# A change to a kernel

A Trainium2 kernel in raw Bass. Each change is traced through the code before it is run; then its result is given, and at the end why.

## The inputs

From the reference program:

~~~python
D_MODEL = 1024
BATCH = 1
SEQ = 256
DEPTH = 1
NSA_HEADS = 8
NSA_KV_HEADS = 2
NSA_HEAD_DIM = 64
CMP_BLOCK = 32
CMP_STRIDE = 16
CMP_HIDDEN = 256
SEL_BLOCK = 64
SEL_TOPK = 8
WINDOW = 512
Q_BLOCK = 64
FORCE_BONUS = 1e4
GLA_HEADS = 4
GLA_KEY_DIM = 64
GLA_VAL_DIM = 128
GLA_CHUNK = 64
GLA_GATE_RANK = 16
GLA_TAU = 16.0
ROPE_THETA = 500000.0
ROPE_DIM = NSA_HEAD_DIM // 4
N_EXPERTS = 32
TOP_K = 4
D_FF = 1024
SWIGLU_LIMIT = 7.0
SWIGLU_ALPHA = 1.702
EXPERT_BLOCK = 256
EPS = 1e-6
NEG_INF = -1e30
NSA_WIDTH = NSA_HEADS * NSA_HEAD_DIM
NSA_KV_WIDTH = NSA_KV_HEADS * NSA_HEAD_DIM
GLA_KEY_WIDTH = GLA_HEADS * GLA_KEY_DIM
GLA_WIDTH = GLA_HEADS * GLA_VAL_DIM
IN_SIZES = (NSA_WIDTH, NSA_KV_WIDTH, NSA_KV_WIDTH, NSA_KV_WIDTH, NSA_KV_WIDTH, NSA_KV_WIDTH, NSA_KV_WIDTH,
            NSA_HEADS * 3, GLA_KEY_WIDTH, GLA_KEY_WIDTH, GLA_WIDTH, GLA_GATE_RANK, GLA_WIDTH)
IN_WIDTH = sum(IN_SIZES)
kernel_name = 'hybrid_nsa_gla_moe_block'
~~~

The reference program's inputs, by name, type and shape:

~~~text
x: float32 [1, 256, 1024]
positions: int32 [1, 256]
norm1_g: float32 [1, 1024]
w_in: float32 [1, 1024, 2856]
nsa_q_norm_g: float32 [1, 64]
nsa_k_norm_g: float32 [1, 3, 64]
cmp_pos_k: float32 [1, 32, 64]
cmp_w1_k: float32 [1, 2048, 256]
cmp_w2_k: float32 [1, 256, 64]
cmp_pos_v: float32 [1, 32, 64]
cmp_w1_v: float32 [1, 2048, 256]
cmp_w2_v: float32 [1, 256, 64]
gla_w_gate: float32 [1, 16, 256]
gla_b_gate: float32 [1, 256]
gla_norm_g: float32 [1, 128]
w_out: float32 [1, 1024, 1024]
norm2_g: float32 [1, 1024]
w_router: float32 [1, 1024, 32]
b_router: float32 [1, 32]
w_gate_up: float32 [1, 32, 1024, 2048]
b_gate_up: float32 [1, 32, 2048]
w_down: float32 [1, 32, 1024, 1024]
b_down: float32 [1, 32, 1024]
~~~

## The kernel

This version passes the check below. Parts that the changes do not touch are left out, as marked.

~~~python
import math
import numpy as np
import concourse.bass as bass
from concourse import mybir
from contextlib import ExitStack
F32 = mybir.dt.float32
I32 = mybir.dt.int32
ALU = mybir.AluOpType
ACT = mybir.ActivationFunctionType
AX = mybir.AxisListType
P = 128
S, D = 256, 1024
NT = S // P
DK = D // P
DH = 64
# ... lines 16 to 21 left out
GH, DV, CH = 4, 128, 64
RANK = 16
GTAU = 16.0
E, TOPK, FF = 32, 4, 1024
CAP = 64
ROUNDS = S // CAP
# ... lines 28 to 30 left out
THETA, RD = 500000.0, 16
# ... lines 32 to 43 left out
UP_PIECES, DN_PIECES = 4, 2
UP_K, DN_K = DK // UP_PIECES, DK // DN_PIECES
PROJ_BANKS = [4, 5, 6, 7, 4, 5, 6, 7, 6, 7, 6, 7]
UNITS = [(0, 0, 0), (1, 0, 0), (0, 1, 0), (0, 1, 1), (1, 1, 0), (1, 1, 1)]
# ... lines 48 to 60 left out
def decoder_layer(nc, x, positions, norm1_g, w_in, nsa_q_norm_g, nsa_k_norm_g, cmp_pos_k, cmp_w1_k, cmp_w2_k,
# ... lines 62 to 64 left out
    with ctx:
# ... lines 66 to 74 left out
        ident = sb("ident", [P, P])
        ones = sb("ones", [P, P])
# ... lines 77 to 79 left out
        gates4 = sb("gates4", [P, NT, ROUNDS * E + 2])
# ... lines 81 to 83 left out
        gt2 = sb("gt2", [P, 2 * DK])
# ... lines 85 to 101 left out
        xt = sb("xt", [P, DK, S])
# ... lines 103 to 139 left out
        vecs = sb("vecs", [1, 4 * DH + DV + E])
        gt = sb("gt", [P, NT, 24 + RANK])
        grows = sb("grows", [DK, P])
        grows2 = sb("grows2", [UP_PIECES, UP_K * P])
# ... lines 144 to 151 left out
        after = sb("after", [P, P])
# ... lines 153 to 159 left out
        rope = sb("rope", [P, 5, NT, RD // 2])
# ... lines 161 to 173 left out
        ot = at("ot", [P, DK, S], F32, a_at)
        gsq = at("gsq", [P, 2, 512], F32, shared + 4096)
        x1t = at("x1t", [P, DK, S], F32, b_at)
# ... lines 177 to 180 left out
        banks = [ctx.enter_context(nc.psum_tensor(f"bank{i}", [P, 512], F32)) for i in range(8)]
# ... lines 182 to 192 left out
        ms_x, rs_x, nw_x, rq_x = stc(NT), stc(NT), stc(NT), stc(NT)
# ... lines 194 to 200 left out
        smax, sden, scoef = stc(len(UNITS), HQ), stc(len(UNITS), HQ), stc(len(UNITS), HQ)
        lg, lgm = stc(NT, E + TOPK), stc(NT, E + TOPK)
# ... lines 203 to 214 stand in the diff
            "actf onehot pgr pgw slots pgt ys comb tail0 tail1 tail2 tail3 ").split()}
        def split_k(w):
            return w.rearrange("(k p) n -> p k n", p=P)
        def front_slot(i):
            width = 280 + RANK if i == 0 else 512
            return stage[i % NSLOT][:, 0:DK * width].rearrange("p (k n) -> p k n", k=DK)
# ... lines 221 to 255 left out
        def front_used(eng, i):
            if i < NP:
                eng.wait_ge(s["proj_full"], NT * (i + 1))
            elif i < NP + 2:
                eng.wait_ge(s["h_full"], i - NP + 1)
            else:
                eng.wait_ge(s["wo_full"], i - NP + 1)
        block = ctx.enter_context(nc.Block())
        @block.sync
        def _(sp):
# ... lines 266 to 284 left out
            for c in range(NRING):
# ... lines 286 to 290 left out
                elif i == NSLOT + 1:
                    sp.wait_ge(s["o_full"], 1)
                else:
                    sp.wait_ge(s["oc_half"], 2)
# ... lines 295 to 313 left out
            for j in range(DN_PIECES):
# ... lines 315 to 317 left out
                for half in range(2):
                    part = slice(SLOTW // 2 * half, SLOTW // 2 * (half + 1))
                    sp.dma_start(place_for(i)[:, part], expert_source(this, UP_PIECES + j)[:, part])\
                        .then_inc(s[f"tail{2 * j + half}"], 16)
# ... lines 322 to 327 left out
        def _(pool):
            c = [0]
            def step(ins):
                c[0] += 1
                ins.then_inc(s["const"], 1)
                pool.wait_ge(s["const"], c[0])
# ... lines 334 to 340 stand in the diff
            step(nc.gpsimd.memset(glrt[:], 1.0))
            step(nc.gpsimd.memset(ones[:], 1.0))
            small = [
# ... lines 344 to 346 left out
                (vecs[:, 0:DH], nsa_q_norm_g[0:1, :]),
                (vecs[:, DH:4 * DH], nsa_k_norm_g.rearrange("o b d -> o (b d)")),
                (vecs[:, 4 * DH:4 * DH + DV], gla_norm_g[0:1, :]),
                (vecs[:, 4 * DH + DV:], b_router[0:1, :]),
# ... lines 351 to 354 left out
            late = [
                (w2[:, 0, :, :], split_k(cmp_w2_k[0])),
                (w2[:, 1, :, :], split_k(cmp_w2_v[0])),
                (wrt[:].rearrange("p (j i) e -> p j (i e)", i=UP_K), w_router[0].rearrange("(j p i) e -> p j (i e)", p=P, i=UP_K)),
            ] + [(bdn[r * E:(r + 1) * E, :], b_down[0][:, 512 * (r % 2):512 * (r % 2) + 512]) for r in range(4)]
            assert len(small) == N_SMALL and len(late) == N_LATE
            pool.wait_ge(s["stage0"], 16)
            pool.wait_ge(s["ms_x"], 2)
            for dst, src in small:
                pool.dma_start(dst, src, allow_slow_non_contiguous=True).then_inc(s["small"], 16)
# ... lines 365 to 384 left out
        def _(act):
# ... lines 386 to 390 left out
            def evac(n):
# ... lines 392 to 395 left out
                act.wait_ge(s["proj_full"], n + 1)
# ... lines 397 to 409 left out
                last.then_inc(s["proj"], 1)
            def exps(u):
                br, ti, half = UNITS[u]
                keys = P * (ti + 1)
                act.wait_ge(s["nmax"], u + 1)
                for h in range(HKV):
                    for n in range(heads_of(u) // HKV):
                        v = pb[:, u % 2, h, n * keys:(n + 1) * keys]
                        c = h * (heads_of(u) // HKV) + n
                        nc.scalar.activation(v, v, ACT.Exp, bias=smax[:, u, c:c + 1], scale=SCALE,
                                             accum_out=sden[:, u, c:c + 1]).then_inc(s["pexp"], 1)
            def evac_pt(u):
                if u:
                    act.wait_ge(s["pv_full"], u)
# ... lines 424 to 429 stand in the diff
                act.wait_ge(s["ms_x"], ti + 1)
            act.wait_ge(s["rsx"], 1)
# ... lines 432 to 434 left out
            act.wait_ge(s["const"], 3)
            act.wait_ge(s["glrt_full"], 1)
            nc.scalar.copy(glrt[0:RANK, :], banks[0][0:RANK, 0:S]).then_inc(s["glrt"], 1)
            evac(3)
            act.wait_ge(s["bias_full"], 1)
            nc.scalar.copy(bias_t[:], banks[1][:].rearrange("p (k e) -> p k e", e=E)).then_inc(s["bias"], 1)
# ... lines 441 to 446 left out
            act.wait_ge(s["rope"], 1)
            nc.scalar.activation(rope[:, 2, :, :], rope[:, 0, :, :], ACT.Sin)
            nc.scalar.activation(rope[:, 3, :, :], rope[:, 0, :, :], ACT.Sin, scale=0.5).then_inc(s["sin"], 1)
# ... lines 450 to 457 left out
            nc.scalar.copy(post[:], banks[0][:, 256:288].rearrange("p (c k) -> p c k", c=2)).then_inc(s["post"], 1)
# ... lines 459 to 468 left out
            act.wait_ge(s["proj"], 2)
            nc.scalar.activation(gsig, gt[:, :, 0:24], ACT.Tanh, scale=0.5).then_inc(s["gsg"], 1)
            for ti in range(NT):
                act.wait_ge(s["qt_full"], ti + 1)
                nc.scalar.copy(qt[:, :, ti * P:(ti + 1) * P], banks[4 + ti][:].rearrange("p (g t) -> p g t", g=G))\
# ... lines 474 to 478 left out
            for ti in range(NT):
                act.wait_ge(s["qr_full"], ti + 1)
                nc.scalar.copy(qrt[:, :, ti * P:(ti + 1) * P], banks[1 + ti][:].rearrange("p (g t) -> p g t", g=G))\
                    .then_inc(s["qrt"], 1)
            act.wait_ge(s["qr_full"], 3)
            nc.scalar.copy(kst[:], banks[4][:].rearrange("p (b t) -> p b t", b=2)).then_inc(s["qrt"], 1)
            exps(0)
            act.wait_ge(s["ht_full"], 1)
            nc.scalar.copy(hidt[:], banks[5][:, 0:2 * (CH + NCW)].rearrange("p (k n) -> p k n", k=2)).then_inc(s["hidt"], 1)
            exps(1)
            evac_pt(0)
            exps(2)
            evac_pt(1)
            act.wait_ge(s["kct_full"], 1)
# ... lines 493 to 502 stand in the diff
            evac_pt(3)
            evac(10)
            exps(5)
            evac_pt(4)
            evac(11)
            act.wait_ge(s["proj_full"], NT * NP)
            act.wait_ge(s["proj"], 10)
# ... lines 510 to 513 left out
                nc.scalar.activation(v, v, ACT.Exp, scale=SCALE).then_inc(s["cexp"], 1)
            evac_pt(5)
            act.wait_ge(s["pv_full"], 6)
# ... lines 517 to 527 stand in the diff
                    .then_inc(s["ot_gla"], 1)
            def square(q):
                m, ti = QUARTERS[q]
                act.wait_ge(s["x1"], q + 1)
                if q == 0:
                    act.wait_ge(s["glaout"], 1)
                nc.scalar.activation(sqx[:, m, :], xr[:, ti, 512 * m:512 * (m + 1)], ACT.Square,
                                     accum_out=ms2[:, ti, m:m + 1]).then_inc(s["sqy"], 1)
            def root(ti):
                act.wait_ge(s["sd"], 2 * ti + 1)
                nc.scalar.activation(sd_y[:, ti:ti + 1], ms2[:, ti, 1:2], ACT.Sqrt, scale=1.0 / D,
                                     bias=half_y[:, ti:ti + 1]).then_inc(s["sd"], 1)
            def x1t_evac(q):
                m, ti = QUARTERS[q]
                act.wait_ge(s["x1t_full"], q + 1)
                nc.scalar.copy(x1t[:, 4 * m:4 * m + 4, ti * P:(ti + 1) * P],
                               banks[4 + q][:].rearrange("p (k t) -> p k t", k=4)).then_inc(s["x1t"], 1)
# ... lines 545 to 547 left out
            act.wait_ge(s["sqy"], 2)
            root(0)
            act.wait_ge(s["sqy"], 1)
# ... lines 551 to 553 left out
            act.wait_ge(s["sqy"], 2)
            square(3)
            act.wait_ge(s["sqy"], 4)
            root(1)
            x1t_evac(3)
            act.wait_ge(s["ntop"], 1)
            nc.scalar.activation(gate, lgr, ACT.Exp).then_inc(s["gexp"], 1)
# ... lines 561 to 564 left out
            def down_out(c, g=None):
                consumed(act, c, g)
                nc.scalar.copy(ys[:], down_bank[:]).then_inc(s["ys"], 1)
            def slots_out(n):
                act.wait_ge(s["slots"], n + 1)
                nc.scalar.copy(pgt[:], x_bank[:, 0:S]).then_inc(s["pgt"], 1)
# ... lines 571 to 574 left out
            nc.scalar.copy(gtt[:], banks[6][:, 0:S]).then_inc(s["gtt"], 1)
# ... lines 576 to 593 left out
            for ti in range(NT):
                act.wait_ge(s["comb"], last_step * NT + (ti + 1))
                nc.scalar.copy(yout[:, ti, 0:512], banks[2 * ti][:]).then_inc(s["yout_act"], 1)
        @block.vector
        def _(dve):
# ... lines 599 to 627 left out
            def rows_in(n, first=False):
                dve.wait_ge(s["xfill"], n + 1)
                x_rows = x_bank[:].rearrange("p (k n) -> p k n", k=DK)
                if first:
                    V.tensor_tensor(xs[:, 0:4, :], x_rows[:, 0:4, :], bc(gt2[:, DK:DK + 4], CAP), ALU.mult)\
                        .then_inc(s["xs_first"], 1)
                    V.tensor_tensor(xs[:, 4:DK, :], x_rows[:, 4:DK, :], bc(gt2[:, DK + 4:2 * DK], CAP), ALU.mult)\
                        .then_inc(s["xs"], 1)
                else:
# ... lines 637 to 645 stand in the diff
                V.tensor_tensor(xt[:, 4 * half:4 * half + 4, ti * P:(ti + 1) * P],
                                banks[q][:].rearrange("p (k t) -> p k t", k=4),
                                bc(gt2[:, 4 * half:4 * half + 4], P), ALU.mult).then_inc(s["xt"], 1)
            dve.wait_ge(s["ms_x"], NT)
            link(V.tensor_scalar(ms_x, ms_x, 1.0 / D, EPS, ALU.mult, ALU.add))
            rsqrt(ms_x, rs_x, nw_x).then_inc(s["rsx"], 1)
            dve.wait_ge(s["rsx"], 1)
# ... lines 653 to 656 left out
            dve.wait_ge(s["rows_full"], 1)
            heads = banks[3][:, 0:4 * DH].rearrange("p (b d) -> p b d", d=DH)
            V.tensor_copy(g12[:, 0:HQ, :], heads[:, 0:1, :].to_broadcast([P, HQ, DH]))
# ... lines 660 to 665 stand in the diff
            dve.wait_ge(s["small"], 16 * N_SMALL)
            posf = rope[:, 4, 0, 0:NT]
            link(V.tensor_copy(posf, poss[:]))
            link(V.tensor_tensor(rope[:, 0, :, :], bc(posf, RD // 2),
                                 invf[:].unsqueeze(1).to_broadcast([P, NT, RD // 2]), ALU.mult))
            link(V.tensor_scalar(rope[:, 1, :, :], rope[:, 0, :, :], 1 / (2 * math.pi), MAGIC, ALU.mult, ALU.add))
            link(V.tensor_scalar(rope[:, 1, :, :], rope[:, 1, :, :], -MAGIC, None, ALU.add))
            for c in TWO_PI:
                link(V.scalar_tensor_tensor(out=rope[:, 0, :, :], in0=rope[:, 1, :, :], scalar=-c,
                                            in1=rope[:, 0, :, :], op0=ALU.mult, op1=ALU.add))
            V.tensor_scalar(rope[:, 0, :, :], rope[:, 0, :, :], PI32, -PI32, ALU.min, ALU.max).then_inc(s["rope"], 1)
            dve.wait_ge(s["const"], N_CONST)
# ... lines 678 to 681 left out
            V.tensor_tensor(wrt[:], wrt[:], bc(gt2[:, DK:2 * DK], E), ALU.mult)
# ... lines 683 to 688 left out
            dve.wait_ge(s["sin"], 1)
            link(V.tensor_tensor(rope[:, 3, :, :], rope[:, 3, :, :], rope[:, 3, :, :], ALU.mult))
            link(V.tensor_scalar(rope[:, 3, :, :], rope[:, 3, :, :], -2.0, 1.0, ALU.mult, ALU.add))
            def norm_heads(ti):
                dve.wait_ge(s["proj"], 5 + ti)
# ... lines 694 to 699 left out
            def turn_heads(ti):
                sin = rope[:, 2, ti, :].unsqueeze(1).to_broadcast([P, 12, RD // 2])
# ... lines 702 to 736 left out
            def soft(u):
                br, ti, half = UNITS[u]
# ... lines 739 to 752 left out
            def weigh(u):
                br, ti, half = UNITS[u]
                per = heads_of(u) // HKV
                dve.wait_ge(s["pexp"], exps_to(u))
                co = scoef[:, u, 0:heads_of(u)]
                link(V.reciprocal(co, sden[:, u, 0:heads_of(u)]))
                link(V.tensor_tensor(co.rearrange("p (h g) -> p h g", h=HKV), co.rearrange("p (h g) -> p h g", h=HKV),
                                     gates[:, ti, :, 1 + br].rearrange("p (h g) -> p h g", h=HKV)
                                     [:, :, per * half:per * (half + 1)], ALU.mult))
                v = pb[:, u % 2].rearrange("p h (g k) -> p (h g) k", g=per)
                V.tensor_tensor(v, v, bc(co, 512 // per), ALU.mult).then_inc(s["scaled"], 1)
            def gla_rows(ti):
                dve.wait_ge(s["bexp"], 1)
                dve.wait_ge(s["proj_full"], 7 + ti)
# ... lines 767 to 774 left out
            weigh(0)
# ... lines 776 to 782 left out
            link(rsqrt(ms_k[0:NCW, :], rs_k[0:NCW, :], nw_k[0:NCW, :]))
            V.scalar_tensor_tensor(out=kcn[:], in0=kcn[:], scalar=rs_k[0:NCW, :], in1=gk0[:],
# ... lines 785 to 792 stand in the diff
                dve.wait_ge(s["at_full"], 1)
# ... lines 794 to 801 stand in the diff
                u = banks[2 + ci % 2][:, (ci // 2) * 256:(ci // 2) * 256 + 256].rearrange("p (h d) -> p h d", h=2)
                if ci == 0:
                    last = V.tensor_copy(sta[:, :, 0, :], u)
                else:
                    for hp in range(2):
                        last = V.scalar_tensor_tensor(out=sta[:, hp, ci, :], in0=sta[:, hp, ci - 1, :],
                                                      scalar=dect[:, hp, ci:ci + 1], in1=u[:, hp, :],
# ... lines 809 to 811 left out
            weigh(5)
# ... lines 813 to 844 left out
            dve.wait_ge(s["sgr"], 1)
            link(V.scalar_tensor_tensor(out=gr[:], in0=sgr[:], scalar=1.0, in1=gr[:], op0=ALU.add, op1=ALU.mult))
# ... lines 847 to 853 stand in the diff
                last = V.tensor_reduce(msv[:, :, :, par], gsq[:, par, :].rearrange("p (t h d) -> p t h d", t=2, h=2),
                                       AX.X, ALU.add)
            link(last)
            link(V.tensor_scalar(ms_g, ms_g, 1.0 / DV, EPS, ALU.mult, ALU.add))
            link(rsqrt(ms_g, rs_g, nw_g))
            dve.wait_ge(s["grg"], 1)
            for ti in range(NT):
                for hp in range(2):
                    for par in range(2):
                        h = 2 * hp + par
                        last = V.scalar_tensor_tensor(out=go[:, ti, h * DV:(h + 1) * DV],
                                                      in0=banks[6 + par][:, (2 * ti + hp) * DV:(2 * ti + hp + 1) * DV],
                                                      scalar=rs_g[:, ti, h:h + 1], in1=gr[:, ti, h * DV:(h + 1) * DV],
                                                      op0=ALU.mult, op1=ALU.mult)
                last.then_inc(s["glaout"], 1)
            def residual(q):
                m, ti = QUARTERS[q]
                dve.wait_ge(s["wo_full"], q + 1)
                cols = slice(512 * m, 512 * (m + 1))
                V.tensor_tensor(xr[:, ti, cols], banks[2 * ti + m][:], xr[:, ti, cols], ALU.add).then_inc(s["x1"], 1)
            def half_square(ti):
                dve.wait_ge(s["sqy"], 2 * ti + 1)
                V.tensor_scalar(half_y[:, ti:ti + 1], ms2[:, ti, 0:1], 1.0 / D, EPS, ALU.mult, ALU.add).then_inc(s["sd"], 1)
            def root(ti):
                c = slice(ti, ti + 1)
                dve.wait_ge(s["sqy"], 2 * ti + 2)
                dve.wait_ge(s["sd"], 2 * ti + 1)
                link(V.scalar_tensor_tensor(out=ms_y[:, c], in0=ms2[:, ti, 1:2], scalar=1.0 / D, in1=half_y[:, c],
                                            op0=ALU.mult, op1=ALU.add))
                dve.wait_ge(s["sd"], 2 * ti + 2)
                link(V.reciprocal(rs_y[:, c], sd_y[:, c]))
                link(newton(ms_y[:, c], rs_y[:, c], nw_y[:, c]))
            def choose(ti):
                dve.wait_ge(s["rt_full"], ti + 1)
# ... lines 888 to 893 left out
                V.tensor_tensor(msk[:, ti, :], lgm[:, ti, 0:E], lg[:, ti, 0:E], ALU.not_equal).then_inc(s["msk"], 1)
# ... lines 895 to 905 left out
            dve.wait_ge(s["msk"], NT)
            V.tensor_tensor(lgr, lg[:, :, 0:E], bc(ntop, E), ALU.add).then_inc(s["ntop"], 1)
            V.memset(gates4[:, :, ROUNDS * E:], 0.0)
            V.memset(posm[:, :, ROUNDS * E:], -1.0)
            dve.wait_ge(s["pos_full"], 1)
# ... lines 911 to 916 left out
            dve.wait_ge(s["cnt_full"], 1)
# ... lines 918 to 925 left out
            dve.wait_ge(s["gexp"], 1)
# ... lines 927 to 929 left out
            V.tensor_tensor(gate, gate, bc(gsum, E), ALU.mult).then_inc(s["gate"], 1)
            dve.wait_ge(s["gate"], 1)
            for r in range(ROUNDS):
                last = V.tensor_copy(gates4[:, :, r * E:(r + 1) * E], gate)
            last.then_inc(s["gates4"], 1)
            dve.wait_ge(s["gates4"], 1)
# ... lines 936 to 957 left out
            def slot_gates(n):
                V.tensor_tensor(pgr[:], slots_of(2), place_of(posm, n, 1, 1), ALU.is_equal).then_inc(s["pgr"], 1)
                dve.wait_ge(s["pgr"], n + 1)
                V.tensor_tensor(pgw[:], pgr[:], place_of(gates4, n, 1, 1), ALU.mult).then_inc(s["pgw"], 1)
# ... lines 962 to 968 left out
            with dve.Fori(0, groups) as g:
                for r in range(NSTEP):
                    it = dve.snap(g * NSTEP + (r + 1), min_val=1, max_val=ROUNDS * E - 2)
                    lin_out(body_piece(r, UP_PIECES - 1), g)
# ... lines 973 to 978 left out
            lin_out(body_piece(0, UP_PIECES - 1), groups)
# ... lines 980 to 986 left out
        def _(pe):
            mm, tp = nc.tensor.matmul, nc.tensor.transpose
            pe.wait_ge(s["const"], 2)
            for ti in range(NT):
                pe.wait_ge(s[f"xin{ti}"], 16)
                for half in range(2):
                    for k in range(4):
                        c = 4 * half + k
# ... lines 995 to 1006 stand in the diff
                piece, ti = n // NT, n % NT
                width += RANK * (name == "w")
                if part != 1:
                    front_arrived(pe, piece)
# ... lines 1011 to 1017 stand in the diff
                        pe.wait_ge(s["proj"], n - 3)
                    elif n in (8, 9):
                        pe.wait_ge(s["qd"], n - 7)
                    elif n in (10, 11):
                        pe.wait_ge(s["proj"], n - 3)
                for k in range(DK) if part is None else range(4 * part, 4 * part + 4):
                    last = mm(banks[PROJ_BANKS[n]][:, 0:width], xt[:, k, ti * P:(ti + 1) * P],
                              front_slot(piece)[:, k, 0:width], start=k == 0, stop=k == DK - 1)
                if part != 0:
                    last.then_inc(s["proj_full"], 1)
            def pair(ti, g):
                return rr[:, ti, HKV * g:HKV * (g + 1), :]
            def heads_turned(ti, b, told):
                for g in range(G):
                    last = tp(b[:, g * P:(g + 1) * P], pair(ti, g), ident[:])
                last.then_inc(s[told], 1)
            def hidden(first, end):
                for k in range(first, end):
                    for c in range(2):
                        last = mm(banks[3][CH * c:CH * c + NCW, 0:HID], tb[:, c, k, :],
                                  comp_slot(NP + c)[:, k, :], start=k == 0, stop=k == 15)
                return last
            def scores(u):
                br, ti, half = UNITS[u]
# ... lines 1042 to 1059 left out
            def values(u):
                br, ti, half = UNITS[u]
                first = u == 0 or (ti == 1 and UNITS[u - 1][1] == 0)
                for h in range(HKV):
                    pe.wait_ge(s["pts"], HKV * u + h + 1)
                    for k in range(ti + 1):
                        v = kv[:, k, 256 + 128 * br + h * DH:256 + 128 * br + (h + 1) * DH]
                        for a in range(2):
# ... lines 1068 to 1070 left out
                            else:
                                dst = banks[5][a * DH:(a + 1) * DH, h * 256 + half * P:h * 256 + (half + 1) * P]
                                src = pt[:, h, (2 * a + k) * P:(2 * a + k + 1) * P]
                            last = mm(dst, v, src, start=first and h == 0 and k == 0, stop=True, skip_group_check=True)
                last.then_inc(s["pv_full"], 1)
            project(0)
            project(1)
            project(2)
            pe.wait_ge(s["proj"], 2)
            pe.wait_ge(s["xt"], 4)
            for ti in range(NT):
                last = tp(banks[0][0:RANK, ti * P:(ti + 1) * P], gt[:, ti, 24:24 + RANK], ident[:])
            last.then_inc(s["glrt_full"], 1)
# ... lines 1084 to 1090 stand in the diff
            last.then_inc(s["bias_full"], 1)
            pe.wait_ge(s["glrt"], 1)
            for ti in range(NT):
                last = mm(banks[2][:, ti * 256:(ti + 1) * 256], glrt[:, ti * P:(ti + 1) * P], wgate[:], start=True, stop=True)
            last.then_inc(s["z_full"], 1)
            project(4)
            pe.wait_ge(s["proj"], 4)
            pe.wait_ge(s["gains"], 1)
            for c in range(2):
                for ti in range(NT):
                    last = tp(banks[3][:, (2 * c + ti) * P:(2 * c + ti + 1) * P], kv[:, ti, c * P:(c + 1) * P], ident[:])
            last.then_inc(s["kx_full"], 1)
            for c in range(2):
                last = tp(banks[0][:, 256 + 16 * c:256 + 16 * c + 16], posl[:, c, :], ident[0:16, 0:16])
            last.then_inc(s["post_full"], 1)
            project(5)
            pe.wait_ge(s["loga"], 1)
            pe.wait_ge(s["const"], N_CONST)
            pe.wait_ge(s["bias"], 1)
            pe.wait_ge(s["post"], 1)
            for ti in range(NT):
                mm(banks[2][:, ti * 256:(ti + 1) * 256], tri[:], loga[:, ti, :], start=True, stop=True)
                mm(banks[1][:, ti * 256:(ti + 1) * 256], after[:], loga[:, ti, :], start=True, stop=True)
            for ti in range(NT):
                for hp in range(2):
                    last = mm(banks[0][:, 300 + hp * 4 + ti * 2:300 + hp * 4 + ti * 2 + 2], loga[:, ti, hp * P:(hp + 1) * P],
# ... lines 1117 to 1119 left out
            pe.wait_ge(s["proj"], 5)
            heads_turned(0, banks[4], "qt_full")
            for c in range(2):
                front_arrived(pe, NP + c)
# ... lines 1124 to 1129 stand in the diff
            hidden(8, 16).then_inc(s["h_full"], 2)
            pe.wait_ge(s["bexp"], 1)
# ... lines 1132 to 1135 left out
            for br in range(2):
                for ti in range(NT):
# ... lines 1138 to 1150 stand in the diff
                last = tp(banks[5][:, k * (CH + NCW):(k + 1) * (CH + NCW)], hid[0:CH + NCW, k * P:(k + 1) * P],
# ... lines 1152 to 1158 stand in the diff
                for k in range(2):
# ... lines 1160 to 1173 stand in the diff
            for n, src in enumerate((qd, kd)):
                for hp in range(2):
                    for ti in range(NT):
# ... lines 1177 to 1186 stand in the diff
            for ti in range(NT):
                for hp in range(2):
                    for par in range(2):
                        last = mm(banks[2 + par][:, (2 * ti + hp) * P:(2 * ti + hp + 1) * P],
# ... lines 1191 to 1200 stand in the diff
            for first in ((0, 1), (2,)):
                for hp in range(2):
                    for ci in first:
                        ti, r = ci // 2, 64 * (ci % 2)
                        for par in range(2):
                            h = 2 * hp + par
                            c0 = (ci // 2) * 256 + hp * DV
                            last = mm(banks[2 + ci % 2][par * 64:par * 64 + 64, c0:c0 + DV],
# ... lines 1209 to 1215 stand in the diff
            for ti in range(NT):
                for g in range(G):
                    for h in range(HKV):
                        last = mm(banks[h][:, ti * 64 + g * NCMP:ti * 64 + (g + 1) * NCMP],
# ... lines 1220 to 1226 stand in the diff
            for ti in range(NT):
                for hp in range(2):
                    for par in range(2):
                        h = 2 * hp + par
# ... lines 1231 to 1238 stand in the diff
                        if ci:
                            for par in range(2):
                                last = mm(banks[6 + par][64 * j:64 * j + 64, c0:c0 + DV],
# ... lines 1242 to 1254 stand in the diff
                    for ti in range(NT):
                        h = ti ^ swap
                        last = mm(banks[4 + ti][a * DH:(a + 1) * DH, h * 256:(h + 1) * 256],
                                  vcs[h * HKO:h * HKO + NCMP, :],
                                  pt[h * HKO:h * HKO + NCMP, ti, :].rearrange("p (g a q) -> p a g q", a=2, q=P)[:, a],
                                  start=False, stop=True, skip_group_check=True)
                last.then_inc(s["oc_half"], 1)
                pe.wait_ge(s["oc_half"], swap + 1)
            def project_out(q, first, end):
                m, ti = QUARTERS[q]
                i = NP + 2 + m
                front_arrived(pe, i)
                for k in range(first, end):
                    last = mm(banks[2 * ti + m][:], ot[:, k, ti * P:(ti + 1) * P], front_slot(i)[:, k, :],
# ... lines 1269 to 1277 stand in the diff
                    last = tp(banks[4 + ti][:, k * P:(k + 1) * P], go[:, ti, k * P:(k + 1) * P], ident[:])
                last.then_inc(s["goT_full"], 1)
            def rows_turned(q):
                m, ti = QUARTERS[q]
                pe.wait_ge(s["x1"], q + 1)
                for c in range(4):
                    last = tp(banks[4 + q][:, c * P:(c + 1) * P], features(ti, 4 * m + c), ident[:])
                last.then_inc(s["x1t_full"], 1)
            def route(ti):
                pe.wait_ge(s["x1t"], 2 * ti + 2)
                for k in range(DK):
                    last = mm(banks[4 + ti][:, 0:E], x1t[:, k, ti * P:(ti + 1) * P], wrt[:, k, :],
                              start=k == 0, stop=k == DK - 1)
                last.then_inc(s["rt_full"], 1)
            def gated_bias():
                for r in range(4):
                    mm(banks[r][:], gtt[r * E:(r + 1) * E, (r // 2) * P:(r // 2 + 1) * P], bdn[r * E:(r + 1) * E, :],
                       start=False, stop=True, skip_group_check=True)
            def keep_rows(ti):
                for m in range(2):
                    mm(banks[2 * ti + m][:], ident[:], xr[:, ti, 512 * m:512 * (m + 1)], start=True, stop=True)
            pe.wait_ge(s["ot_gla"], 1)
            project_out(0, 4, DK)
            pe.wait_ge(s["ot_gla"], 2)
# ... lines 1302 to 1310 left out
            pe.wait_ge(s["x1"], 4)
            keep_rows(0)
            pe.wait_ge(s["msk"], 2)
            mm(banks[6][:, 0:NT * E], stri[:], msk.rearrange("p t e -> p (t e)"), start=True, stop=False)
            mm(banks[6][:, E:2 * E], ones[:], msk[:, 0, :], start=False, stop=True).then_inc(s["pos_full"], 1)
            for ti in range(NT):
                last = mm(banks[4][:, 0:E], ones[:], msk[:, ti, :], start=ti == 0, stop=ti == 1)
            last.then_inc(s["cnt_full"], 1)
# ... lines 1319 to 1363 left out
            pe.wait_ge(s["x1t"], 4)
# ... lines 1365 to 1373 left out
            pe.wait_ge(s["gates4"], 1)
            pe.wait_ge(s["cnt_full"], 1)
# ... lines 1376 to 1416 left out
            for j in range(DN_PIECES):
                i = slot_of(body_piece(0, PIECES) + j)
                for half in range(2):
                    pe.wait_ge(s[f"tail{2 * j + half}"], 16)
# ... lines 1421 to 1443 left out
~~~

## The check

Each version is built for the chip and then run in the instruction-level simulator with its race detector on. The run must end, and the outputs must be finite and agree with the reference within bounds. A version can fail by a data race, a semaphore race, a deadlock, NaN or inf, wrong values, a read of memory that it has not written, or a refusal by the build. The simulator fills memory that was never written with NaN and refuses most reads of bytes that still belong to an earlier tile. The race detector takes semaphore waits and drains, with what follows from them, as order. Queue order serves between TensorE's matmuls and transposes, except in the row-tile case below; on another engine it does not order a compute instruction's write after an earlier compute instruction's read, whatever the distance. It also counts as data races, when nothing orders them, two engines on one PSUM bank and 32-partition quadrant, reads included; two matmuls from different row tiles of one tiling mode into one bank and quadrant; and two Pool instructions in which different Q7 cores both read or both write the same 16 partitions, the cores being counted from each operand's start partition. A wait on an engine's compute instruction covers its earlier compute instructions. Most reads of SBUF or PSUM bytes last written under another tensor's name are refused, padding included.

## Change 1, to the kernel above

~~~diff
--- before.py
+++ after.py
@@ -203,12 +203,12 @@
         top, msk, gate, lgr = stc(NT, 8), stc(NT, E), stc(NT, E), stc(NT, E)
         gsum, ntop = stc(NT), stc(NT)
         s = {n: ctx.enter_context(nc.semaphore("s_" + n)) for n in (
-            "xin0 xin1 grows g1_full g1t xt_full xt ms_x rsx proj_full proj small const act dve rope sin "
+            "xin0 xin1 grows1 grows g1_full g1t xt_full xt ms_x rsx proj_full proj small const act dve rope sin "
             "late rows_full gains glrw glrt_full glrt bias_full bias z_full absz e1 loga b_full bexp dec qd qdt_full qdt at_full ats "
             "u_full sta sgr grg o_full gsq glaout kx_full kx post_full post tb h_full sigh hid ht_full hidt "
             "kc_full kcn kct_full kct gsg rn qt_full qt qr_ready qr_full qrt "
             "sc_full soft nmax pexp scaled pt_full pts pv_full cs_full csub cexp pc pct_full pct oc_half "
-            "ot goT_full ot_gla wo_full x1 sqy sd x1t_full x1t rt_full msk ntop gexp gate gates4 pos_full cnt_full "
+            "ot ot_late goT_full ot_gla wo_full x1 sqy sd x1t_full x1t rt_full msk ntop gexp gate gates4 pos_full cnt_full "
             "rounds gt_full gtt yout yout_act out "
             "stage0 stage1 stage2 stage3 stage4 stage5 stage6 stage7 stage8 "
             "used0 used1 used2 used3 used4 used5 used6 used7 used8 xfill xs_first xs oh gu_hi gu_lo up_t glu_in lin_in clamp lin_mul sigm "
@@ -334,7 +334,6 @@
             def select(t, compare_op, fill, base, pattern, mult):
                 step(nc.gpsimd.affine_select(out=t, in_=t, compare_op=compare_op, fill=fill, base=base,
                                              pattern=pattern, channel_multiplier=mult))
-            pool.dma_start(grows[0:DK, :], norm1_g[0].rearrange("(k p) -> k p", p=P)).then_inc(s["grows"], 16)
             pool.dma_start(grows2[:], norm2_g[0].rearrange("(j q) -> j q", j=UP_PIECES)).then_inc(s["grows"], 16)
             step(nc.gpsimd.memset(ident[:], 0.0))
             select(ident[:], ALU.not_equal, 1.0, 0, [[-1, P]], 1)
@@ -424,6 +423,7 @@
                 for h in range(HKV):
                     act.wait_ge(s["pt_full"], HKV * u + h + 1)
                     nc.scalar.copy(pt[:, h, :], banks[2 + h][:]).then_inc(s["pts"], 1)
+            act.dma_start(grows[:], norm1_g[0].rearrange("(k p) -> k p", p=P)).then_inc(s["grows1"], 16)
             for ti in range(NT):
                 act.wait_ge(s[f"xin{ti}"], 16)
                 nc.scalar.activation(junk[:], xr[:, ti, :], ACT.Square, accum_out=ms_x[:, ti:ti + 1]).then_inc(s["ms_x"], 1)
@@ -493,10 +493,10 @@
             nc.scalar.copy(kct[0:DH, :], banks[5][0:DH, 384:384 + NCMP])
             nc.scalar.copy(kct[DH:P, :], banks[5][0:DH, 384 + HKO:384 + NCW]).then_inc(s["kct"], 1)
             evac(8)
-            exps(3)
             for n, t in enumerate((qdt, kdt)):
                 act.wait_ge(s["qdt_full"], n + 1)
                 nc.scalar.copy(t[:], banks[2 + n][:].rearrange("p (h t) -> p h t", h=2)).then_inc(s["qdt"], 1)
+            exps(3)
             evac_pt(2)
             evac(9)
             exps(4)
@@ -517,11 +517,13 @@
             for ti in range(NT):
                 act.wait_ge(s["pct_full"], ti + 1)
                 nc.scalar.copy(pt[0:DH, ti, :], banks[2 + ti][0:DH, :]).then_inc(s["pct"], 1)
+            act.wait_ge(s["oc_half"], 2)
+            for half in range(2):
+                nc.scalar.copy(ot[:, 2 * half:2 * half + 2, 0:P],
+                               banks[4][:, S * half:S * (half + 1)].rearrange("p (k t) -> p k t", k=2)).then_inc(s["ot"], 1)
             for par in range(2):
                 act.wait_ge(s["o_full"], 1)
                 nc.scalar.activation(gsq[:, par, :], banks[6 + par][:], ACT.Square).then_inc(s["gsq"], 1)
-            act.wait_ge(s["oc_half"], 2)
-            nc.scalar.copy(ot[:, 0:4, 0:P], banks[4][:].rearrange("p (k t) -> p k t", k=4)).then_inc(s["ot"], 1)
             for ti in range(NT):
                 act.wait_ge(s["goT_full"], ti + 1)
                 nc.scalar.copy(ot[:, 4:DK, ti * P:(ti + 1) * P], banks[4 + ti][:].rearrange("p (k t) -> p k t", k=4))\
@@ -637,9 +639,7 @@
                     V.tensor_tensor(xs[:], x_rows, bc(gt2[:, DK:2 * DK], CAP), ALU.mult).then_inc(s["xs"], 1)
             dve.wait_ge(s["g1_full"], 1)
             V.tensor_copy(gt2[:, 0:DK], banks[4][:, 0:DK]).then_inc(s["g1t"], 1)
-            V.tensor_copy(gt2[:, DK:2 * DK].rearrange("p (j i) -> p j i", i=UP_K),
-                          banks[4][:, DK:2 * DK].rearrange("p (i j) -> p j i", i=UP_K)).then_inc(s["g1t"], 1)
-            dve.wait_ge(s["g1t"], 2)
+            dve.wait_ge(s["g1t"], 1)
             for q in range(4):
                 dve.wait_ge(s["xt_full"], q + 1)
                 ti, half = q // 2, q % 2
@@ -660,6 +660,8 @@
             for b in range(2):
                 V.tensor_copy(g12[:, HQ + 2 * b:HQ + 2 * b + 2, :], heads[:, 2 + b:3 + b, :].to_broadcast([P, 2, DH]))
             V.tensor_copy(gk0[:], banks[3][0:NCW, DH:2 * DH])
+            V.tensor_copy(gt2[:, DK:2 * DK].rearrange("p (j i) -> p j i", i=UP_K),
+                          banks[3][:, 448:448 + DK].rearrange("p (i j) -> p j i", i=UP_K))
             V.tensor_copy(brt[:], banks[3][:, 4 * DH + DV:4 * DH + DV + E])
             V.tensor_scalar(glag[:], banks[3][:, 4 * DH:4 * DH + DV], 0.5, None, ALU.mult).then_inc(s["gains"], 1)
             dve.wait_ge(s["gains"], 1)
@@ -785,8 +787,8 @@
                                    op0=ALU.mult, op1=ALU.mult).then_inc(s["kcn"], 1)
             weigh(1)
             soft(2)
+            weigh(2)
             soft(3)
-            weigh(2)
             weigh(3)
             soft(4)
             for par in range(2):
@@ -794,8 +796,8 @@
                 V.tensor_tensor(ats[:, par].rearrange("p t h n -> p (t h) n"),
                                 banks[2 + par][:].rearrange("p (a n) -> p a n", a=4),
                                 tri[:].unsqueeze(1).to_broadcast([P, 4, P]), ALU.mult).then_inc(s["ats"], 1)
+            weigh(4)
             soft(5)
-            weigh(4)
             dve.wait_ge(s["u_full"], 1)
             dve.wait_ge(s["dec"], 1)
             for ci in range(3):
@@ -847,7 +849,7 @@
             gr4 = gr[:].rearrange("p t (h d) -> p (t h) d", h=GH)
             V.tensor_tensor(gr4, gr4, glag[:].unsqueeze(1).to_broadcast([P, NT * GH, DV]), ALU.mult).then_inc(s["grg"], 1)
             dve.wait_ge(s["oc_half"], 2)
-            V.tensor_copy(ot[:, 0:4, P:S], banks[5][:].rearrange("p (k t) -> p k t", k=4)).then_inc(s["ot"], 1)
+            V.tensor_copy(ot[:, 0:4, P:S], banks[5][:].rearrange("p (k t) -> p k t", k=4)).then_inc(s["ot_late"], 1)
             msv = ms_g.rearrange("p t (h r) -> p t h r", r=2)
             for par in range(2):
                 dve.wait_ge(s["gsq"], par + 1)
@@ -995,12 +997,8 @@
                         last = tp(banks[2 * ti + half][:, k * P:(k + 1) * P], xr[:, ti, c * P:(c + 1) * P], ident[:])
                     last.then_inc(s["xt_full"], 1)
                 if ti == 0:
-                    pe.wait_ge(s["grows"], 32)
-                    tp(banks[4][:, 0:DK], grows[:], ident[0:DK, 0:DK])
-                    for i in range(UP_K):
-                        last = tp(banks[4][:, DK + UP_PIECES * i:DK + UP_PIECES * (i + 1)],
-                                  grows2.rearrange("j (q i) -> j i q", i=UP_K)[:, i, :], ident[0:UP_PIECES, 0:UP_PIECES])
-                    last.then_inc(s["g1_full"], 1)
+                    pe.wait_ge(s["grows1"], 16)
+                    tp(banks[4][:, 0:DK], grows[:], ident[0:DK, 0:DK]).then_inc(s["g1_full"], 1)
             pe.wait_ge(s["xt"], 4)
             def project(n, part=None):
                 name, c0, width = PROJ[n // NT]
@@ -1011,7 +1009,7 @@
                     if piece == 0:
                         pe.wait_ge(s["glrw"], 16)
                     if n in (0, 1):
-                        pe.wait_ge(s["g1t"], 2)
+                        pe.wait_ge(s["g1t"], 1)
                     elif n in (4, 5):
                         pe.wait_ge(s["proj"], n - 3)
                     elif n in (6, 7):
@@ -1084,7 +1082,12 @@
             project(3)
             pe.wait_ge(s["small"], 16 * N_SMALL)
             pe.wait_ge(s["const"], 4)
-            mm(banks[3][:, 0:4 * DH + DV + E], ones[0:1, :], vecs[:], start=True, stop=True).then_inc(s["rows_full"], 1)
+            mm(banks[3][:, 0:4 * DH + DV + E], ones[0:1, :], vecs[:], start=True, stop=True)
+            pe.wait_ge(s["grows"], 16)
+            for i in range(UP_K):
+                last = tp(banks[3][:, 448 + UP_PIECES * i:448 + UP_PIECES * (i + 1)],
+                          grows2.rearrange("j (q i) -> j i q", i=UP_K)[:, i, :], ident[0:UP_PIECES, 0:UP_PIECES])
+            last.then_inc(s["rows_full"], 1)
             for k in range(2 * FF // P):
                 rows = brow[:].rearrange("e (a q i) -> e a i q", q=P, i=DN_K)[:, k // DN_K, k % DN_K, :]
                 last = tp(banks[1][:, k * E:(k + 1) * E], rows, ident[0:E, 0:E])
@@ -1124,6 +1127,7 @@
             pe.wait_ge(s["tb"], 8)
             pe.wait_ge(s["kx"], 4)
             hidden(0, 8)
+            project(6, 0)
             pe.wait_ge(s["rn"], 2)
             pe.wait_ge(s["proj"], 6)
             heads_turned(1, banks[5], "qt_full")
@@ -1138,13 +1142,13 @@
                     last = tp(banks[4][:, (2 * br + ti) * P:(2 * br + ti + 1) * P],
                               rr[:, ti, HQ + 2 * br:HQ + 2 * br + 2, :], ident[:])
             last.then_inc(s["qr_full"], 1)
-            project(6, 0)
+            project(6, 1)
             pe.wait_ge(s["dec"], 1)
             pe.wait_ge(s["post"], 1)
             pe.wait_ge(s["glrt"], 1)
             pe.wait_ge(s["qrt"], 3)
             scores(0)
-            project(6, 1)
+            project(7, 0)
             pe.wait_ge(s["hid"], 2)
             pe.wait_ge(s["qt"], 2)
             for k in range(2):
@@ -1152,7 +1156,7 @@
                           ident[0:CH + NCW, 0:CH + NCW])
             last.then_inc(s["ht_full"], 1)
             scores(1)
-            project(7, 0)
+            project(7, 1)
             turned(0)
             pe.wait_ge(s["hidt"], 1)
             for c in range(2):
@@ -1160,14 +1164,14 @@
                     last = mm(banks[5][0:NCW, 256 + c * DH:256 + (c + 1) * DH], hidt[:, k, CH * c:CH * c + NCW],
                               w2[:, c, k, :], start=k == 0, stop=k == 1)
             last.then_inc(s["kc_full"], 1)
-            project(7, 1)
+            project(8, 0)
             values(0)
             scores(2)
-            project(8, 0)
+            project(8, 1)
             turned(1)
             pe.wait_ge(s["kcn"], 2)
             tp(banks[5][0:DH, 384:384 + NCW], kcn[:], ident[0:NCW, 0:NCW]).then_inc(s["kct_full"], 1)
-            project(8, 1)
+            project(9, 0)
             values(1)
             scores(3)
             pe.wait_ge(s["qd"], 2)
@@ -1177,10 +1181,10 @@
                         last = tp(banks[2 + n][:, hp * S + ti * P:hp * S + (ti + 1) * P], src[:, ti, hp * P:(hp + 1) * P],
                                   ident[:])
                 last.then_inc(s["qdt_full"], 1)
-            project(9, 0)
+            project(9, 1)
             pe.wait_ge(s["qdt"], 2)
             turned(2)
-            project(9, 1)
+            project(10, 0)
             pe.wait_ge(s["kct"], 1)
             values(2)
             scores(4)
@@ -1191,10 +1195,10 @@
                                   kdt[par * 64:par * 64 + 64, hp, ti * P:(ti + 1) * P],
                                   qdt[par * 64:par * 64 + 64, hp, ti * P:(ti + 1) * P], start=True, stop=True)
             last.then_inc(s["at_full"], 1)
-            project(10, 0)
+            project(10, 1)
             pe.wait_ge(s["ats"], 2)
             turned(3)
-            project(10, 1)
+            project(11, 0)
             values(3)
             scores(5)
             pe.wait_ge(s["proj"], 8)
@@ -1209,7 +1213,7 @@
                                       kstate[r:r + 64, ti, h * 64:(h + 1) * 64], gv[r:r + 64, ti, h * DV:(h + 1) * DV],
                                       start=True, stop=True)
             last.then_inc(s["u_full"], 1)
-            project(11, 0)
+            project(11, 1)
             pe.wait_ge(s["sta"], 3)
             turned(4)
             pe.wait_ge(s["soft"], HKV * 6)
@@ -1220,7 +1224,6 @@
                                   qt[h * DH:(h + 1) * DH, g, ti * P:(ti + 1) * P], kct[h * DH:(h + 1) * DH, :],
                                   start=True, stop=True)
             last.then_inc(s["cs_full"], 1)
-            project(11, 1)
             values(4)
             turned(5)
             pe.wait_ge(s["proj"], 10)
@@ -1231,8 +1234,8 @@
                         c0 = (2 * ti + hp) * DV
                         mm(banks[6 + par][:, c0:c0 + DV], ats[:, par, ti, hp, :], gv[:, ti, h * DV:(h + 1) * DV],
                            start=ti == 0 and hp == 0, stop=True, skip_group_check=True)
-            for ti in range(NT):
-                for hp in range(2):
+            def state_part(hp):
+                for ti in range(NT):
                     c0 = (2 * ti + hp) * DV
                     for j in range(2):
                         ci = 2 * ti + j
@@ -1242,13 +1245,15 @@
                                           qdt[par * 64:par * 64 + 64, hp, ti * P + 64 * j:ti * P + 64 * j + 64],
                                           sta[par * 64:par * 64 + 64, hp, ci - 1, :], start=False, stop=True,
                                           skip_group_check=True)
-            last.then_inc(s["o_full"], 1)
+                return last
             values(5)
             pe.wait_ge(s["pc"], 1)
             for ti in range(NT):
                 for g in range(G):
                     last = tp(banks[2 + ti][0:DH, g * P:(g + 1) * P], pcs[:, ti, g, :], ident[:])
                 last.then_inc(s["pct_full"], 1)
+            state_part(0)
+            state_part(1).then_inc(s["o_full"], 1)
             pe.wait_ge(s["pct"], 2)
             for swap in range(2):
                 for a in range(2):
@@ -1269,9 +1274,14 @@
                               start=k == 0, stop=k == DK - 1)
                 if end == DK:
                     last.then_inc(s["wo_full"], 1)
+            pe.wait_ge(s["ot"], 1)
+            project_out(0, 0, 2)
             pe.wait_ge(s["ot"], 2)
-            for q in range(4):
-                project_out(q, 0, 4)
+            project_out(0, 2, 4)
+            project_out(1, 0, 4)
+            pe.wait_ge(s["ot_late"], 1)
+            project_out(2, 0, 4)
+            project_out(3, 0, 4)
             for ti in range(NT):
                 pe.wait_ge(s["glaout"], ti + 1)
                 for k in range(4):
~~~

### Trace

1. Hunks in order.
 - Semaphores `grows1` and `ot_late` are added.
 - Pool loses its `grows` DMA; `grows2` stays on `grows`. ACT issues the `grows` DMA on `grows1`.
 - ACT: `exps(3)` moves behind the `qdt`/`kdt` copies.
 - ACT: the ot copy out of bank 4 is halved and moves ahead of `gsq`.
 - DVE: the second half of `gt2` comes from bank 3 columns 448:456, no longer bank 4; `g1t` counts to 1.
 - DVE: `weigh(2)` precedes `soft(3)`, and `weigh(4)` precedes `soft(5)`. DVE's ot copy increments `ot_late`.
 - PE: only the `grows` transpose stays in bank 4. The `grows2` transposes follow the `vecs` matmul in bank 3.
 - PE: halves of `project(6..11)` move one place earlier.
 - PE: `state_part` (banks 6, 7) runs after `values(5)` and the pct transposes.
 - PE: `project_out` is split over `ot` 1, `ot` 2 and `ot_late` 1.

2. Norm-gain loads. The ACT DMA writes all of `grows` [8,128], and PE waits `grows1` 16, the full count of one DMA. `grows2` is now the only increment visible on `grows`, and PE waits 16. Could a smaller shared count be met early? Each semaphore now carries one DMA, so 16 means landed. The ACT DMA depends on nothing, and a plain DMA from ACT is legal. `ident` is covered by `const` 2.

3. Bank 4 at the start. DVE reads columns 0:8 and increments `g1t` once; `project(0)` and `project(1)` wait `g1t` 1. No reader of bank 4 remains unordered. No printed wait still asks for 2.

4. Bank 3 gains. The row matmul fills 4*64+128+32 = 416 columns. The transposes take 448 + 4i, i = 0, 1, so 448:456, inside 512. Does a transpose's flag clearing hurt the row sums? The Trainium skill's PSUM page says clearing touches bits, not data, and nothing accumulates there later. `rows_full` now sits on the last transpose, and PE completes in program order, so it covers the row matmul. All operands start at partition 0, so there is one row tile. The earlier reader of bank 3 (xt q=3) is closed by `xt` 4.

5. Reads of `gt2[:, DK:]`. The writer stands before `glag`, which increments `gains`; DVE waits `gains` 1 right after. The `wrt` multiply and `rows_in` are later. The permutation `(i j) -> j i` matches column 448+4i+j as the old one matched 8+4i+j. PE reuses bank 3 for kx after `gains` 1, which covers the new read.

6. `project(6, 0)` moved ahead of `hidden(8, 16)`. It writes bank 6. For n=6 the branch is `proj` n-3 = 3, so `evac(2)` has finished with bank 6; PE had already passed `proj` 5. The open group spans `heads_turned` (bank 5), `hidden` (bank 3) and the bank 4 transposes. The printed lines between hold no bank 6 write; a few lines there are left out.

7. Later halves. `project(7, 0)` waits `proj` 4. `project(8, 0)` now waits `qd` 1 before `values(0)` and `scores(2)`. Can DVE reach `qd` without those? `gla_rows` needs `bexp` and `proj_full` 7 and 8, both incremented by then. Its calls are in left-out lines, but the diff shows DVE from kcn through `soft(2)`, `soft(5)` without them, and `qd` is needed before `qdt`, so they precede kcn. What is ahead of kcn there is `soft(0)`, `soft(1)` and `weigh(0)` (scores 0 and 1, done) and `kc_full` (given before `project(8, 0)`). No cycle arises. `project(9, 0)` waits `qd` 2 the same way.

8. `project(10, 0)` waits `proj` 7. Units 6 and 7 go to DVE, so `evac(8)` is the seventh increment; ACT runs it before the qdt copies. `project(11, 0)` waits `proj` 8, `evac(9)`, which needs `evac_pt(2)` and `project(9, 1)`. `turned(2)` and `project(9, 1)` are both earlier on PE. The order closes.

9. The softmax chain, by hand. ACT: exps 2, evac_pt 1, kct, evac 8, qdt copies, exps 3, evac_pt 2, evac 9, exps 4, evac_pt 3, evac 10, exps 5. DVE: soft 2, weigh 2, soft 3, weigh 3, soft 4, ats, weigh 4, soft 5.
 - `weigh(2)` needs exps 2, which needs only soft 2.
 - qdt copies need `qdt_full`, after `scores(3)`; `scores(3)` needs at most soft 2.
 - exps 3 needs soft 3, which follows `weigh(2)`.
 - `weigh(4)` needs exps 4, needing soft 4 and `evac(9)`; neither needs soft 5.
 - `scores(5)` needs `values(3)`, thus evac_pt 3, after exps 4. exps 5 needs soft 5, issued after `weigh(4)`.
 The counts `scaled`, `nmax` and `pexp` still rise in unit order. `pb[:, u % 2]` reuse is guarded inside left-out `soft` lines; units are still taken in order.

10. qdt banks 2 and 3: PE passes `values(1)` (`pts` 4) before writing and `qdt` 2 before `turned(2)`, so moving `exps(3)` alters no bank order.

11. `project(11, 1)` before `turned(4)`: bank 7 only; `evac(11)` still comes after `evac_pt(4)`, which gets `turned(4)`. The wait `proj` 10 before the output matmuls in banks 6 and 7 remains.

12. `state_part`. Intra matmuls open banks 6 and 7 with one start each. `values(5)` uses bank 5 and the pct transposes 2, 3, so the bits of 6 and 7 stay set. State matmuls add with `start=False`; swapping the ti and hp loops only permutes disjoint columns. For ti=0, j=0 `ci` is 0 and is skipped; j=1 sets `last` before the return. Each par keeps its own bank, so row tiles 0 and 64 do not share one. `o_full` is later but precedes `pct` 2; ACT's pct copies precede its `o_full` wait, so no cycle shows.

13. ot. ACT waits `oc_half` 2, which follows `o_full` on PE, so any overlay protection for `ot` and `gsq` only strengthens. Half 0 reads columns 0:256 into k 0:2, half 1 256:512 into 2:4. `project_out(0, 0, 2)` after `ot` 1 reads k 0, 1 of ti 0. The `sqy` counts imply q = 2*ti + m, so q 0, 1 need ti 0 (`ot` 2) and q 2, 3 need ti 1 (`ot_late` 1). Does writing banks 0 to 3 early meet a reader? Banks 0, 1 held the compressed scores, consumed before `pc` 1; banks 2, 3 are closed by `pct` 2. Banks 4, 5 are rewritten after `ot` 2, `ot_late` 1 and `glaout`.

14. Weighing. No printed line leaves an access unordered or a cycle closed. The riskiest new access is `project_out(0, 0, 2)` reading `ot` early, closed by ACT's increment per half and PE's `ot` 1 and 2. Next is `gt2` from bank 3, closed by `gains`. The remaining doubt is in left-out lines. The forecast is a pass.

Verdict before the run: it passes the check (chance of passing: 86 in 100).

### Result

The version passed the check. It also gave the right result on a Trainium2 chip.

## Why change 1 passed

A near version failed with a data race:

~~~text
RaceCondition: Single-core race (core 0)
READ(qdt_86) without proper synchronization with prior op WRITE(ot_141) which is Activation instruction #100, but this READ is only synchronized with Activation instructions through #99.
Prior Instruction I-620 : ACT TensorCopy wait:S[s_oc_half]>=2 out=[dt.float32@ot_141_set:[[2048, 128], [256, 4], [1, 128]]] in=[dt.float32@bank4_set:[[512, 128], [1, 512]]]  update:S[s_ot]++1
[cut]
~~~

From that version to this one (the hunks that bear on the fault; 3 others are left out):

~~~diff
--- before.py
+++ after.py
@@ -519,5 +519,7 @@
                 nc.scalar.copy(pt[0:DH, ti, :], banks[2 + ti][0:DH, :]).then_inc(s["pct"], 1)
             act.wait_ge(s["oc_half"], 2)
-            nc.scalar.copy(ot[:, 0:4, 0:P], banks[4][:].rearrange("p (k t) -> p k t", k=4)).then_inc(s["ot"], 1)
+            for half in range(2):
+                nc.scalar.copy(ot[:, 2 * half:2 * half + 2, 0:P],
+                               banks[4][:, S * half:S * (half + 1)].rearrange("p (k t) -> p k t", k=2)).then_inc(s["ot"], 1)
             for par in range(2):
                 act.wait_ge(s["o_full"], 1)
@@ -1252,4 +1254,5 @@
                 last.then_inc(s["pct_full"], 1)
             state_part(0)
+            state_part(1).then_inc(s["o_full"], 1)
             pe.wait_ge(s["pct"], 2)
             for swap in range(2):
@@ -1263,5 +1266,4 @@
                 last.then_inc(s["oc_half"], 1)
                 pe.wait_ge(s["oc_half"], swap + 1)
-            state_part(1).then_inc(s["o_full"], 1)
             def project_out(q, first, end):
                 m, ti = QUARTERS[q]
~~~

The tightest place is the memory that `ot` shares with `qdt`. The message pairs READ(qdt_86) with WRITE(ot_141), and `ot` is an `at(...)` overlay; the address of `qdt` is not printed. In this version `state_part(1).then_inc(s["o_full"], 1)`, whose matmuls read `qdt`, stands on PE ahead of the matmuls that increment `oc_half`. ACT writes `ot` only after `act.wait_ge(s["oc_half"], 2)`. A wait on an engine's compute instruction covers its earlier compute instructions, and the Trainium skill's TensorE page says matmuls complete in program order. So reaching `oc_half` 2 means every `qdt` read is done; DVE's `ot` copy waits on the same count.

In the near version `state_part(1)` stood after the loop that increments `oc_half`. I-620, the ACT copy from bank4 with `wait:S[s_oc_half]>=2`, could then overwrite `qdt` before those reads. The message says the read was synchronized only through Activation #99, while the write is #100. The reader is likely a matmul of `state_part(1)`; its id is cut. Moving that call is the cure. Splitting the ACT copy into halves does not order the `qdt` read.

The trace in hindsight. The forecast was right. Step 13 decided it, partly: it put `oc_half` 2 behind `o_full` on PE but never named the `qdt` reads.
False: step 13, "only strengthens": for `ot` the order is unchanged, since `oc_half` 2 guarded the copy before too; only `gsq` waits for more. Step 9, "needs only soft 2": `exps(2)` also queues behind `exps(1)` and `evac_pt(0)`, so it needs `turned(0)`; these are earlier, so no cycle. Step 4, "nothing accumulates there later": `hidden` later accumulates in bank 3, but it opens with `start=k == 0` after `gains` 1, so the row sums are not hurt. Step 14 calls `project_out(0, 0, 2)` the riskiest; the near run shows the overlay was.
Steps 6, 7, 9 and 13 (`pc`) rested on left-out lines. The pass settles the doubts about cycles and reuse for this build.

To carry over. When matmuls move past the increment that lets another engine write an overlaid tensor, check that every read of the old tensor still stands before that increment in TensorE order.
